# Start-up of the relative-bias rows: head groups reordered on the tensor engine, their PSUM evacuation divided between the scalar and vector engines, and the first sum of squares moved out of the first norm

A Trainium2 kernel in raw Bass, reviewed for correctness before it was run.

## The reference

~~~python
import math
import jax, jax.numpy as jnp
from jax import lax
import numpy as np
D_MODEL = 1024
BATCH = 1
SEQ = 2048
DEPTH = 1
CONV_WIDTH = D_MODEL // 2
CONV_K = 3
HEAD_DIM = 64
N_HEADS = (D_MODEL - CONV_WIDTH) // HEAD_DIM
N_KV_HEADS = 2
GQA_GROUP = N_HEADS // N_KV_HEADS
ATTN_WIDTH = N_HEADS * HEAD_DIM
KV_WIDTH = N_KV_HEADS * HEAD_DIM
WINDOW = 128
BLK = 128
NUM_BUCKETS = 32
MAX_DISTANCE = 128
MAX_EXACT = NUM_BUCKETS // 2
D_FF = 2816
FFN_K = 3
EPS = 1e-6
NEG_INF = -1e30
IN_WIDTH = 3 * CONV_WIDTH + ATTN_WIDTH + 2 * KV_WIDTH
kernel_name = "hybrid_shortconv_swa_sink_convffn"
def rms_norm(x, g):
    xf = x.astype(jnp.float32)
    y = xf * lax.rsqrt(jnp.mean(xf * xf, axis=-1, keepdims=True) + EPS)
    return (y * g.astype(jnp.float32)).astype(x.dtype)
def causal_dwconv(x, w):
    K = w.shape[0]
    S = x.shape[1]
    xp = jnp.pad(x, ((0, 0), (K - 1, 0), (0, 0)))
    y = xp[:, 0:S] * w[0]
    for k in range(1, K):
        y = y + xp[:, k:k + S] * w[k]
    return y
def band_offsets():
    q = jnp.arange(BLK, dtype=jnp.int32)[:, None]
    j = jnp.arange(2 * BLK, dtype=jnp.int32)[None, :]
    return q + BLK - j
def t5_band_bias(rel_table, d):
    n = jnp.maximum(d, 0)
    nf = jnp.maximum(n, 1).astype(jnp.float32)
    large = MAX_EXACT + (jnp.log(nf / MAX_EXACT) / math.log(MAX_DISTANCE / MAX_EXACT)
                         * (NUM_BUCKETS - MAX_EXACT)).astype(jnp.int32)
    large = jnp.minimum(large, NUM_BUCKETS - 1)
    bucket = jnp.where(n < MAX_EXACT, n, large)
    bias = rel_table[bucket].astype(jnp.float32)
    return bias.transpose(2, 0, 1).reshape(N_KV_HEADS, GQA_GROUP, BLK, 2 * BLK)
def band_blocks(t):
    Bn, S = t.shape[0], t.shape[1]
    nb = S // BLK
    tb = t.reshape(Bn, nb, BLK, N_KV_HEADS, HEAD_DIM)
    prev = jnp.pad(tb, ((0, 0), (1, 0), (0, 0), (0, 0), (0, 0)))[:, :-1]
    return jnp.concatenate([prev, tb], axis=2)
def sliding_window_attention(q, k, v, sinks, bias, d):
    Bn, S = q.shape[0], q.shape[1]
    nb = S // BLK
    qb = q.reshape(Bn, nb, BLK, N_KV_HEADS, GQA_GROUP, HEAD_DIM)
    kband = band_blocks(k)
    vband = band_blocks(v)
    scale = HEAD_DIM ** -0.5
    logits = jnp.einsum('bnqhgd,bnkhd->bnhgqk', qb, kband).astype(jnp.float32) * scale + bias
    within = (d >= 0) & (d < WINDOW)
    key_pos = (jnp.arange(nb, dtype=jnp.int32)[:, None, None] - 1) * BLK \
        + jnp.arange(2 * BLK, dtype=jnp.int32)[None, None, :]
    valid = within[None] & (key_pos >= 0)
    logits = jnp.where(valid[None, :, None, None], logits, NEG_INF)
    sink = sinks.astype(jnp.float32).reshape(1, 1, N_KV_HEADS, GQA_GROUP, 1, 1)
    m = jnp.maximum(jnp.max(logits, axis=-1, keepdims=True), sink)
    p = jnp.exp(logits - m)
    denom = jnp.sum(p, axis=-1, keepdims=True) + jnp.exp(sink - m)
    probs = (p / denom).astype(v.dtype)
    out = jnp.einsum('bnhgqk,bnkhd->bnqhgd', probs, vband)
    return out.reshape(Bn, S, ATTN_WIDTH)
def setup_inputs(seed: int = 0) -> dict:
    key = jax.random.key(seed)
    ks = jax.random.split(key, 17)
    f32 = jnp.float32
    def nrm(k, shape, scale):
        return jax.random.normal(k, shape, f32) * scale
    def gain(k, shape):
        return 1.0 + 0.02 * jax.random.normal(k, shape, f32)
    return {
        "x": jax.random.normal(ks[0], (BATCH, SEQ, D_MODEL), f32),
        "norm_mix_g": gain(ks[1], (DEPTH, D_MODEL)),
        "w_in": nrm(ks[2], (DEPTH, D_MODEL, IN_WIDTH), D_MODEL ** -0.5),
        "conv_w": nrm(ks[3], (DEPTH, CONV_K, CONV_WIDTH), CONV_K ** -0.5),
        "q_norm_g": gain(ks[4], (DEPTH, HEAD_DIM)),
        "k_norm_g": gain(ks[5], (DEPTH, HEAD_DIM)),
        "rel_bias_table": nrm(ks[6], (NUM_BUCKETS, N_HEADS), 0.5),
        "sinks": nrm(ks[7], (DEPTH, N_HEADS), 1.0),
        "out_norm_conv_g": gain(ks[8], (DEPTH, CONV_WIDTH)),
        "out_norm_attn_g": gain(ks[9], (DEPTH, ATTN_WIDTH)),
        "w_out": nrm(ks[10], (DEPTH, CONV_WIDTH + ATTN_WIDTH, D_MODEL), (CONV_WIDTH + ATTN_WIDTH) ** -0.5),
        "norm_ffn_g": gain(ks[11], (DEPTH, D_MODEL)),
        "w_up": nrm(ks[12], (DEPTH, D_MODEL, 2 * D_FF), D_MODEL ** -0.5),
        "ffn_conv_w": nrm(ks[13], (DEPTH, FFN_K, 2 * D_FF), FFN_K ** -0.5),
        "ffn_conv_b": nrm(ks[14], (DEPTH, 2 * D_FF), 0.02),
        "w_down": nrm(ks[15], (DEPTH, D_FF, D_MODEL), D_FF ** -0.5),
    }
def reference(x, norm_mix_g, w_in, conv_w, q_norm_g, k_norm_g, rel_bias_table, sinks,
              out_norm_conv_g, out_norm_attn_g, w_out, norm_ffn_g, w_up, ffn_conv_w,
              ffn_conv_b, w_down):
    Bn, S, _ = x.shape
    d = band_offsets()
    bias = t5_band_bias(rel_bias_table, d)
    h = x
    for l in range(DEPTH):
        u = rms_norm(h, norm_mix_g[l])
        proj = jnp.einsum('bsd,de->bse', u, w_in[l])
        c0 = 0
        gate_b = proj[..., c0:c0 + CONV_WIDTH]; c0 += CONV_WIDTH
        gate_c = proj[..., c0:c0 + CONV_WIDTH]; c0 += CONV_WIDTH
        hc = proj[..., c0:c0 + CONV_WIDTH]; c0 += CONV_WIDTH
        q = proj[..., c0:c0 + ATTN_WIDTH]; c0 += ATTN_WIDTH
        k = proj[..., c0:c0 + KV_WIDTH]; c0 += KV_WIDTH
        v = proj[..., c0:c0 + KV_WIDTH]
        y_conv = gate_b * causal_dwconv(gate_c * hc, conv_w[l])
        q = rms_norm(q.reshape(Bn, S, N_HEADS, HEAD_DIM), q_norm_g[l])
        k = rms_norm(k.reshape(Bn, S, N_KV_HEADS, HEAD_DIM), k_norm_g[l])
        v = v.reshape(Bn, S, N_KV_HEADS, HEAD_DIM)
        y_attn = sliding_window_attention(q, k, v, sinks[l], bias, d)
        y = jnp.concatenate([rms_norm(y_conv, out_norm_conv_g[l]),
                             rms_norm(y_attn, out_norm_attn_g[l])], axis=-1)
        h = h + jnp.einsum('bse,ed->bsd', y, w_out[l])
        u = rms_norm(h, norm_ffn_g[l])
        up = jnp.einsum('bsd,df->bsf', u, w_up[l])
        up = causal_dwconv(up, ffn_conv_w[l]) + ffn_conv_b[l]
        g, val = up[..., :D_FF], up[..., D_FF:]
        h = h + jnp.einsum('bsf,fd->bsd', jax.nn.silu(g) * val, w_down[l])
    return h
_drawn_inputs = setup_inputs
def setup_inputs(seed=0):
    import zlib
    import numpy as np
    out = dict(_drawn_inputs(seed))
    spreads = {}
    factors = {'q_norm_g': 5.825,
     'k_norm_g': 4.992,
     'sinks': 181.303,
     'out_norm_conv_g': 56.372,
     'out_norm_attn_g': 54.425,
     'norm_ffn_g': 13.514,
     'ffn_conv_b': 13.788}
    for name, (base, spread) in spreads.items():
        noise = np.random.default_rng([zlib.crc32(name.encode()), seed]).standard_normal(out[name].shape)
        drawn = base * np.exp(spread * noise) if base else spread * noise
        out[name] = __import__('jax').numpy.asarray(drawn.astype(out[name].dtype))
    for name, factor in factors.items():
        out[name] = (out[name] * factor).astype(out[name].dtype)
    return out
~~~

## The kernel before

This version passed the check below.

Parts that the change does not touch are left out, as marked.

~~~python
import math
from contextlib import ExitStack
import numpy as np
import concourse.bass as bass
from concourse import mybir
F32 = mybir.dt.float32
F32R = mybir.dt.float32r
ACT = mybir.ActivationFunctionType
ALU = mybir.AluOpType
LN_EXP_SET, SILU_SET = "natural_log_exp_and_others", "silu_and_others"
AXIS_X = mybir.AxisListType.X
P = 128
D_MODEL, SEQ = 1024, 2048
CONV_WIDTH, ATTN_WIDTH, HEAD_DIM, N_HEADS, N_KV = 512, 512, 64, 8, 2
KV_WIDTH = N_KV * HEAD_DIM
D_FF = 2816
NUM_BUCKETS, MAX_DISTANCE, WINDOW = 32, 128, 128
MAX_EXACT = NUM_BUCKETS // 2
EPS = 1e-6
MASKED = -1e30
T = 512
CHUNKS = SEQ // T
KD = D_MODEL // P
QT = N_HEADS // 2
CT = CONV_WIDTH // P
BLOCKS = T // P
HALVES = 2 * BLOCKS
FT = D_FF // P
PART_A, PART_B = 12, 10
SLOTS = 4
RAW_SLOTS = 2
U_K, U_V, U_Q, U_CONV = 0, 1, 2, 2 + QT
U_OUT = U_CONV + 3 * CT
U_UP_A = U_OUT + KD
U_DOWN_A = U_UP_A + 2 * PART_A
U_UP_B = U_DOWN_A + PART_A * KD // 8
U_DOWN_B = U_UP_B + 2 * PART_B
UNITS = U_DOWN_B + PART_B * KD // 8
T_OUT = U_OUT
T_UP_A = T_OUT + KD
T_DOWN_A = T_UP_A + 2 * PART_A
T_UP_B = T_DOWN_A + KD
T_DOWN_B = T_UP_B + 2 * PART_B
TILES = T_DOWN_B + KD
DOWN_ENDS = {n: sorted({k for k in range(1, n * KD + 1) if k % 8 == 0 or k % n == 0}) for n in (PART_A, PART_B)}
E_DOWN_A = U_DOWN_A
E_UP_B = E_DOWN_A + len(DOWN_ENDS[PART_A])
E_DOWN_B = E_UP_B + 2 * PART_B
EVENTS = E_DOWN_B + len(DOWN_ENDS[PART_B])
# ... lines 50 to 59 left out
ST_MIX, ST_K, ST_Q, ST_ATTN, ST_CONV, ST_FFN = 0, 1, 2, 2 + QT, 3 + QT, 4 + QT
STATS = 5 + QT
N_MIX, N_K, N_Q = 0, KD, KD + 1
NORMED = N_Q + QT
Q_MIX, Q_CONV = 0, KD
Q_FFN = Q_CONV + CT
SQUARES = Q_FFN + KD
BANK_USES = ([(t, 0, t) for t in range(U_CONV)] + [(t, 0, t % 3) for t in range(U_CONV, T_OUT)]
# ... lines 68 to 71 left out
BANKS = 6
USES = [sum(bank == b for _, _, bank in BANK_USES) for b in range(BANKS)]
# ... lines 74 to 78 left out
V_MIX_G, V_FFN_G = 0, KD
V_CONV_G = 2 * KD
V_ATTN_G = V_CONV_G + CT
V_Q_G = V_ATTN_G + QT
V_K_G = V_Q_G + 1
V_CONV_W = V_K_G + 1
V_SINKS = V_CONV_W + 3 * CT
V_FFN = V_SINKS + N_HEADS
V_COLS = V_FFN + FT * 2 * 4
REL = 3 * P
def build_layer(nc, x, weights, vectors, rel_table, fixed, bucket_rows, bias_rows, out):
    ctx = ExitStack()
    with ctx:
        def sb(name, shape, dt=F32):
            return ctx.enter_context(nc.sbuf_tensor(name, shape, dt))
        def sem(name):
            return ctx.enter_context(nc.semaphore(name))
# ... lines 96 to 123 left out
        up = shared[:, 3 * T:5 * T + 4].rearrange("p (n t) -> p n t", n=2)
        bias = sb("bias", [P, N_HEADS, 2 * P])
        vec = sb("vec", [P, V_COLS])
        table = sb("table", [NUM_BUCKETS + 1, N_HEADS])
        fix = sb("fix", [P, 2, P])
        mean_model = sb("mean_model", [P, P])[:, :]
        mean_branch = sb("mean_branch", [P, P])[:, :]
        edge = sb("edge", [P, 1])
        eps = sb("eps", [P, 1])
        top = sb("top", [P, N_HEADS])
        neg_sinks = sb("neg_sinks", [P, N_HEADS])
        head_squares = sb("head_squares", [P, BLOCKS])
        neg_top = sb("neg_top", [P, N_HEADS])
        sink_less = sb("sink_less", [P, N_HEADS])
        sink_exp = sb("sink_exp", [P, 2, N_HEADS])
        denom = sb("denom", [P, 2, N_HEADS])
        identity, mean_head = fix[:, 0, :], fix[:, 1, :]
        table_wide = shared[0:NUM_BUCKETS + 1, 0:N_HEADS * P].rearrange("p (n k) -> p n k", n=N_HEADS)
        buckets = shared[0:NUM_BUCKETS + 1, 2 * T:2 * T + REL]
        rows = h[:, 0:REL * N_HEADS // T, :].rearrange("p k t -> p (k t)").rearrange("p (n m) -> p n m", n=N_HEADS)
        psum = ctx.enter_context(nc.psum_tensor("psum", [P, 8, T], F32))
        S_BANK, PT_BANKS, STAT_BANK = 4, (6, 3), 7
        w_loaded = [sem(f"w_loaded{s}") for s in range(RAW_SLOTS)]
        w_hi_done, w_ready = sem("w_hi_done"), sem("w_ready")
        pe_done = sem("pe_done")
        bank_free = [sem(f"bank_free{b}") for b in range(BANKS)]
        stat_done, stat_read, rstd_ready = sem("stat_done"), sem("stat_read"), sem("rstd_ready")
        qk_square = sem("qk_square")
        square_ready, square_added = sem("square_ready"), sem("square_added")
        normed_ready, hi_done, lo_done = sem("normed_ready"), sem("hi_done"), sem("lo_done")
        v_copied, v_turned, v_ready, tails_moved = sem("v_copied"), sem("v_turned"), sem("v_ready"), sem("tails_moved")
        scores_done, top_ready, exp_done = sem("scores_done"), sem("top_ready"), sem("exp_done")
        turned, pt_first, pt_second = sem("turned"), sem("pt_first"), sem("pt_second")
        pv_done, heads_ready = sem("pv_done"), sem("heads_ready")
        heads_squared = sem("heads_squared")
        heads_turned, heads_hi_done, attn_split = sem("heads_turned"), sem("heads_hi_done"), sem("attn_split")
        c_copied, gated_ready, tap_done, y_ready = sem("c_copied"), sem("gated_ready"), sem("tap_done"), sem("y_ready")
        y_hi_done, conv_split = sem("y_hi_done"), sem("conv_split")
        h_ready, h_hi_done, h_split = sem("h_ready"), sem("h_hi_done"), sem("h_split")
        gate_ready, silu_done = sem("gate_ready"), sem("silu_done")
        product_ready, g_hi_done, g_ready = sem("product_ready"), sem("g_hi_done"), sem("g_ready")
        first_loaded = [sem(f"first_loaded{n}") for n in range(2)]
        x_loaded, out_ready, out_stored = sem("x_loaded"), sem("out_ready"), sem("out_stored")
        consts, vec_loaded = sem("consts"), sem("vec_loaded")
        wide_ready, rows_done, rows_copied = sem("wide_ready"), sem("rows_done"), sem("rows_copied")
        rows_stored, bias_loaded = sem("rows_stored"), sem("bias_loaded")
        sink_ready = sem("sink_ready")
        block = ctx.enter_context(nc.Block())
        @block.sync
        def _(sp):
            def load(unit, slot):
                sp.dma_start(w_raw[:, slot, :], weights[bass.ds(unit, 1), :, :].rearrange("a p n -> p (a n)")) \
                  .then_inc(w_loaded[slot], 16)
            sp.dma_start(table[0:NUM_BUCKETS, :], rel_table).then_inc(vec_loaded, 16)
            sp.dma_start(buckets, bucket_rows).then_inc(vec_loaded, 16)
            sp.dma_start(vec[:, :], vectors).then_inc(vec_loaded, 16)
            sp.dma_start(fix[:, :, :], fixed.rearrange("p (n k) -> p n k", n=2)).then_inc(vec_loaded, 16)
            for n in range(2):
                half = slice(n * KD // 2, (n + 1) * KD // 2)
                sp.dma_start(x_in[:, half, :],
                             x[0:1, :, half.start * T:half.stop * T].rearrange("a p (k t) -> p (a k) t", t=T)) \
                  .then_inc(first_loaded[n], 16)
            for s in range(RAW_SLOTS):
                load(s, s)
            sp.wait_ge(rows_copied, 2)
            sp.dma_start(bias_rows.rearrange("n q m -> q n m"), rows).then_inc(rows_stored, 16)
            for s in range(RAW_SLOTS):
                sp.wait_ge(w_ready, s + 1)
                load(RAW_SLOTS + s, s)
            sp.wait_ge(rows_stored, 16)
            skewed = bias_rows.rearrange("n q m -> n (q m)")[:, P - 1:P - 1 + P * (REL - 1)] \
                              .rearrange("n (q m) -> q n m", m=REL - 1)[:, :, 0:2 * P]
            sp.dma_start(bias[:, :, :], skewed).then_inc(bias_loaded, 16)
            with sp.Fori(2, UNITS // RAW_SLOTS) as i:
                for s in range(RAW_SLOTS):
                    unit = sp.snap(i * RAW_SLOTS + s)
                    sp.wait_ge(w_ready, i * RAW_SLOTS + (s + 1 - RAW_SLOTS))
                    load(unit, s)
            with sp.Fori(1, CHUNKS) as c:
                with sp.Fori(0, UNITS // RAW_SLOTS) as i:
                    for s in range(RAW_SLOTS):
                        unit = sp.snap(i * RAW_SLOTS + s)
                        sp.wait_ge(w_ready, c * UNITS + i * RAW_SLOTS + (s + 1 - RAW_SLOTS))
                        load(unit, s)
        @block.gpsimd
        def _(pool):
            with pool.Fori(0, CHUNKS * UNITS // SLOTS) as i:
                for s in range(SLOTS):
                    pool.wait_ge(w_hi_done, i * SLOTS + (s + 1))
                    pool.tensor_tensor(w_lo[:, s, :], w_raw[:, s % RAW_SLOTS, :], w_hi[:, s, :].bitcast(F32),
                                       ALU.subtract).then_inc(w_ready, 1)
        @block.tensor
        def _(pe):
            def product(bank, free, pairs, middle=None, event=True):
                pe.wait_ge(bank_free[bank], free)
                seen = None
                for n, (unit, name, k, last_use, a_hi, a_lo, waits) in enumerate(pairs):
                    if name != seen:
                        pe.wait_ge(w_ready, unit + 1)
                        seen = name
                    for s, v in waits:
# ... lines 225 to 229 left out
                    pe.matmul(psum[:, bank, :], hi, a_lo, start=False, stop=False)
                    mm = pe.matmul(psum[:, bank, :], lo, a_hi, start=False, stop=end)
                    if last_use or (end and event):
                        mm.then_inc(pe_done, 1)
                    if middle and n == len(pairs) // 2 - 1:
                        middle()
# ... lines 236 to 249 left out
            def head_statistic(c):
                pe.wait_ge(heads_squared, c * BLOCKS + BLOCKS)
                pe.wait_ge(stat_read, c * STATS + ST_ATTN)
                for i in range(BLOCKS):
                    mm = pe.matmul(psum[:, STAT_BANK, i * P:(i + 1) * P],
                                   head_squares[:, i:i + 1].broadcast_to([P, P]), identity, start=True, stop=True)
                mm.then_inc(stat_done, 1)
            def statistic(c, index, ready, value, mean, squares):
                pe.wait_ge(ready, value)
                if not (isinstance(c, int) and c == 0 and index == 0):
                    pe.wait_ge(stat_read, c * STATS + index)
                pe.matmul(psum[:, STAT_BANK, :], mean, squares, start=True, stop=True).then_inc(stat_done, 1)
            def qk_statistic(c, n):
                statistic(c, ST_K + n, qk_square, c * (1 + QT) + (n + 1), mean_head, square[:, 0, :])
            def turn_v(c):
                pe.wait_ge(v_copied, c + 1)
                for b in range(BLOCKS):
                    mm = pe.transpose(psum[:, PT_BANKS[0], b * P:(b + 1) * P], v_t[:, b * P:(b + 1) * P], identity)
                mm.then_inc(v_turned, 1)
            def score(c, m):
                i, hf = m // 2, m % 2
# ... lines 271 to 274 left out
                for n in range(2):
                    p = 2 * hf + n
                    for e in range(2):
                        rows = slice(e * HEAD_DIM, (e + 1) * HEAD_DIM)
                        o = psum[:, S_BANK + e, n * 2 * P:(n + 1) * 2 * P]
                        qh, ql = (g[rows, KD + p, i * P:(i + 1) * P] for g in (g_hi, g_lo))
                        kh, kl = (k[rows, i * P:(i + 2) * P] for k in (k_hi, k_lo))
                        pe.matmul(o, qh, kh, start=True, stop=False)
                        pe.matmul(o, qh, kl, start=False, stop=False)
                        mm = pe.matmul(o, ql, kh, start=False, stop=True)
                mm.then_inc(scores_done, 1)
            def turn_probs(c, m):
                pe.wait_ge(exp_done, c * HALVES + (m + 1))
# ... lines 288 to 292 left out
                for e in range(2):
                    for n in range(2):
                        for kt in range(2):
                            at = 2 * n + kt
                            mm = pe.transpose(psum[:, PT_BANKS[e], at * P:(at + 1) * P],
                                              scores[:, 2 * e + n, kt * P:(kt + 1) * P], identity)
                    mm.then_inc(turned, 1)
            def weigh_values(c, m):
                i, hf = m // 2, m % 2
# ... lines 302 to 307 left out
                for e in range(2):
                    for n in range(2):
                        at = (4 * hf + 2 * e + n) * HEAD_DIM
                        for kt in range(2):
                            mm = pe.matmul(psum[:, STAT_BANK, at:at + HEAD_DIM],
                                           probs_t[:, e, (2 * n + kt) * P:(2 * n + kt + 1) * P],
                                           v_sb[:, i + kt, e * HEAD_DIM:(e + 1) * HEAD_DIM],
                                           start=kt == 0, stop=kt == 1)
                mm.then_inc(pv_done, 1)
            def turn_heads(c, i):
                pe.wait_ge(heads_ready, c * BLOCKS + (i + 1))
                pe.wait_ge(pt_first, c * HALVES + min(2 * i + 3, HALVES))
                for p in range(QT):
                    mm = pe.transpose(psum[:, PT_BANKS[0], p * P:(p + 1) * P], heads[:, p * P:(p + 1) * P], identity)
                mm.then_inc(heads_turned, 1)
            def attention_step(c, m):
                if 2 <= m < HALVES + 2:
# ... lines 325 to 345 left out
            def chunk(c, last):
                def unit(n):
                    return c * UNITS + n
                projection(c, U_K, unit(U_K), U_K, u_hi, u_lo, first=(lo_done, c * NORMED + N_MIX))
                projection(c, U_V, unit(U_V), U_V, u_hi, u_lo, middle=lambda: qk_statistic(c, 0))
                projection(c, U_Q, unit(U_Q), U_Q, u_hi, u_lo, middle=lambda: turn_v(c))
                for p in range(1, QT):
                    projection(c, U_Q + p, unit(U_Q + p), U_Q + p, u_hi, u_lo,
                               middle=lambda p=p: qk_statistic(c, p))
                projection(c, U_CONV, unit(U_CONV), U_CONV, u_hi, u_lo, middle=lambda: qk_statistic(c, QT))
                for m in range(3 * CT - 1):
                    projection(c, U_CONV + 1 + m, unit(U_CONV + 1 + m), U_CONV + 1 + m, u_hi, u_lo,
                               middle=(lambda: turn_heads(c, m // 2 - 2)) if m >= 4 and m % 2 == 0 else None)
                    attention_step(c, m)
                branch_part(c, 0, 1, False)
                head_statistic(c)
                branch_part(c, 1, 1, False)
                branch_part(c, 2, 1, False)
                statistic(c, ST_CONV, square_added, c * SQUARES + Q_FFN, mean_branch, square_sum[:, :])
                for d in range(KD):
                    if d >= 3:
                        branch_part(c, d, 1, False)
                    branch_part(c, d, 0, True)
                for n in range(4):
                    projection(c, T_UP_A + n, unit(U_UP_A + n), U_UP_A + n, u_hi, u_lo,
                               first=(h_split, c * KD) if n == 0 else None,
                               middle=None if n != 1 else lambda: statistic(
                                   c, ST_FFN, square_added, c * SQUARES + SQUARES, mean_model, square_sum[:, :]))
                up_projection(c, T_UP_A, U_UP_A, PART_A, start=1)
                down_projection(c, T_DOWN_A, U_DOWN_A, PART_A, 0)
                up_projection(c, T_UP_B, U_UP_B, PART_B)
                nxt = c + 1
                down_projection(c, T_DOWN_B, U_DOWN_B, PART_B, PART_A,
                                None if last else lambda: statistic(nxt, ST_MIX, square_added,
                                                                    nxt * SQUARES + Q_CONV, mean_model,
                                                                    square_sum[:, :]))
            pe.wait_ge(consts, 2)
            pe.wait_ge(vec_loaded, 64)
            pe.wait_ge(wide_ready, 1)
            for n in range(N_HEADS):
                mm = pe.matmul(psum[:, n, 0:REL], table_wide[:, n, :], buckets, start=True, stop=True)
            mm.then_inc(rows_done, 1)
            pe.wait_ge(rows_copied, 2)
            statistic(0, ST_MIX, square_added, Q_CONV, mean_model, square_sum[:, :])
            with pe.Fori(0, CHUNKS - 1) as c:
                chunk(c, False)
            chunk(CHUNKS - 1, True)
        @block.scalar
        def _(act):
            state = [0]
            def split_to(c, n):
                while state[0] < n:
                    u = state[0]
                    before = unit_end(u - SLOTS) if u >= SLOTS else unit_end(u - SLOTS + UNITS) - EVENTS
                    split_one(u, c * (UNITS // RAW_SLOTS) * 16 + 16 * (u // RAW_SLOTS + 1),
                              c * EVENTS + (before + 1))
                    state[0] += 1
            def split_one(name, loads, used):
                slot, raw = name % SLOTS, name % RAW_SLOTS
                act.wait_ge(w_loaded[raw], loads)
                if used is not None:
                    act.wait_ge(pe_done, used)
                act.activation(w_hi[:, slot, :], w_raw[:, raw, :], ACT.Copy).then_inc(w_hi_done, 1)
            def root_of(c, index, used, into=rstd, scale=1.0):
                act.wait_ge(stat_done, c * STATS + (index + 1))
                if used is not None:
                    act.wait_ge(*used)
                act.activation(into[:, :], psum[:, STAT_BANK, :], ACT.Ln, bias=eps[:, :], scale=scale) \
                   .then_inc(stat_read, 1)
                act.drain()
                act.activation(into[:, :], into[:, :], ACT.Exp, scale=-0.5).then_inc(rstd_ready, 1)
            def round_tile(c, n, target):
                act.wait_ge(normed_ready, c * NORMED + (n + 1))
                act.activation(target, normed[:, n % 2, :], ACT.Copy).then_inc(hi_done, 1)
            def done(c, tile):
                act.wait_ge(pe_done, c * EVENTS + (tile_end(tile) + 1))
            def load_x(c):
                act.dma_start(x_in[:, :, :], x[bass.ds(c, 1), :, :].rearrange("a p (k t) -> p (a k) t", k=KD)) \
                   .then_inc(x_loaded, 16)
            def qk_square_of(c, n, tile):
                done(c, tile)
# ... lines 427 to 437 left out
            def attention_step(c, m):
                if 1 <= m < HALVES + 1:
                    act.wait_ge(turned, c * 2 * HALVES + 2 * m)
                    act.activation(probs_t[:, 1, :], psum[:, PT_BANKS[1], :], ACT.Copy).then_inc(pt_second, 1)
                if m >= 3 and m % 2 == 1 and m < HALVES + 2:
                    i = m // 2 - 1
                    act.wait_ge(heads_turned, c * BLOCKS + (i + 1))
                    for p in range(QT):
                        gain = vec[:, V_ATTN_G + p:V_ATTN_G + p + 1]
                        hi = act.activation(g_hi[:, CT + p, i * P:(i + 1) * P],
                                            psum[:, PT_BANKS[0], p * P:(p + 1) * P], ACT.Copy, scale=gain)
                    hi.then_inc(heads_hi_done, 1)
                if m < HALVES:
# ... lines 451 to 456 left out
            def conv_step(c, n):
                j, kind = n // 3, n % 3
                if kind == 0:
                    done(c, U_CONV + n)
                    if j >= 1:
                        act.wait_ge(gated_ready, c * CT + j)
                    act.activation(gate_c, psum[:, bank_of(U_CONV + n), :], ACT.Copy).then_inc(c_copied, 1)
                if kind == 1:
                    act.wait_ge(gated_ready, c * CT + (j + 1))
                    if j >= 1:
                        act.wait_ge(y_ready, c * CT + j)
                    w = V_CONV_W + 3 * j + 2
                    act.activation(conv, gated[:, j, 2:2 + T], ACT.Copy, scale=vec[:, w:w + 1]).then_inc(tap_done, 1)
            def up_phase(c, tile0, unit0, part, f0):
                with act.Fori(0, part // 2) as i:
                    for e in range(2):
# ... lines 473 to 481 left out
                        act.activation(g_hi[:, bass.ds(i * 2 + e, 1), :].rearrange("p a t -> p (a t)"),
                                       product32, ACT.Copy).then_inc(g_hi_done, 1)
                state[0] += 2 * part
            def chunk(c, last):
# ... lines 486 to 490 left out
                act.wait_ge(tails_moved, c + 1)
                act.activation(v_t, psum[:, bank_of(U_V), :], ACT.Copy).then_inc(v_copied, 1)
                root_of(c, ST_K, (normed_ready, c * NORMED + N_K))
                round_tile(c, N_K, k_hi[:, P:P + T])
# ... lines 495 to 497 left out
                act.activation(v_sb[:, 1:1 + BLOCKS, :],
                               psum[:, PT_BANKS[0], :].rearrange("p (b d) -> p b d", b=BLOCKS), ACT.Copy) \
                   .then_inc(v_ready, 1)
                for p in range(QT):
# ... lines 502 to 507 left out
                for m in range(3 * CT - 1):
# ... lines 509 to 511 left out
                    if (1 + m) % 3 == 2:
                        j = (1 + m) // 3
                        act.wait_ge(y_ready, c * CT + (j + 1))
                        gain = vec[:, V_CONV_G + j:V_CONV_G + j + 1]
                        act.activation(g_hi[:, j, :], normed[:, j % 2, :], ACT.Copy, scale=gain).then_inc(y_hi_done, 1)
                        square_tile(c, Q_CONV + j, normed[:, j % 2, :])
                root_of(c, ST_ATTN, None, rstd_attn, 1.0 / ATTN_WIDTH)
                root_of(c, ST_CONV, (normed_ready, c * NORMED + NORMED))
                for d in range(KD):
                    split_to(c, U_OUT + d + 4)
                    act.wait_ge(h_ready, c * KD + (d + 1))
                    gain = vec[:, V_FFN_G + d:V_FFN_G + d + 1]
                    act.activation(u_hi[:, d, :], h[:, d, :], ACT.Copy, scale=gain).then_inc(h_hi_done, 1)
                    square_tile(c, Q_FFN + d, h[:, d, :])
                if not last:
# ... lines 527 to 533 left out
                split_to(c, U_UP_B + 3)
                up_phase(c, T_UP_B, U_UP_B, PART_B, PART_A)
                act.preload_act_table_set(LN_EXP_SET)
                split_to(c, U_DOWN_B + 3)
                if not last:
                    norm_mix_with_splits(c)
                for d in range(KD):
                    split_to(c, min(U_DOWN_B + (d * PART_B) // 8 + 4, UNITS if last else UNITS + 3))
                    if d % 4 == 3:
                        act.wait_ge(out_ready, c * KD + (d + 1))
                        lo = d - 3
                        act.dma_start(out[bass.ds(c, 1), :, lo * T:(lo + 4) * T].rearrange("a p n -> p (a n)"),
                                      h[:, lo:lo + 4, :].rearrange("p k t -> p (k t)")).then_inc(out_stored, 16)
                if not last:
                    split_to(c, UNITS + 3)
            def square_tile(c, n, tile):
                if not (isinstance(c, int) and c == 0 and n < 2):
                    act.wait_ge(square_added, c * SQUARES + (n - 1))
                act.activation(square[:, n % 2, :], tile, ACT.Square).then_inc(square_ready, 1)
            def norm_mix_with_splits(c):
                nxt = c + 1
                act.wait_ge(x_loaded, nxt * 16)
                for k in range(KD):
                    square_tile(nxt, Q_MIX + k, x_in[:, k, :])
                split_to(c, U_DOWN_B + 6)
                root_of(nxt, ST_MIX, (g_ready, nxt * FT))
                for k in range(KD):
                    if k % 2 == 0:
                        split_to(c, U_DOWN_B + -(-(3 + k // 2) * PART_B // 8) + 2)
                    round_tile(nxt, N_MIX + k, u_hi[:, k, :])
            act.preload_act_table_set(LN_EXP_SET)
            act.wait_ge(consts, 2)
            for k in range(KD):
                if k % (KD // 2) == 0:
                    act.wait_ge(first_loaded[k // (KD // 2)], 16)
                square_tile(0, Q_MIX + k, x_in[:, k, :])
                if k == KD - 2:
                    act.wait_ge(rows_done, 1)
                    for n in range(2):
                        heads_of = slice(n * N_HEADS // 2, (n + 1) * N_HEADS // 2)
                        act.activation(rows[:, heads_of, :], psum[:, heads_of, 0:REL], ACT.Copy) \
                           .then_inc(rows_copied, 1)
            split_one(0, 16, None)
            root_of(0, ST_MIX, None)
            for k in range(KD):
                round_tile(0, N_MIX + k, u_hi[:, k, :])
                if k in (1, 5):
                    u = 1 + k // 4
                    split_one(u, 16 * (u // RAW_SLOTS + 1), None)
            with act.Fori(0, CHUNKS - 1) as c:
                chunk(c, False)
            chunk(CHUNKS - 1, True)
            act.wait_ge(out_stored, CHUNKS * 2 * 16 + 1)
        @block.vector
        def _(dve):
            def add_squares(c, first, n):
                for t in range(n):
                    dve.wait_ge(square_ready, c * SQUARES + (first + t + 1))
                    add_square(first + t, t)
            def add_square(n, t):
                if t == 0:
                    dve.tensor_copy(square_sum[:, :], square[:, n % 2, :]).then_inc(square_added, 1)
                else:
                    dve.tensor_tensor(square_sum[:, :], square_sum[:, :], square[:, n % 2, :], ALU.add) \
                       .then_inc(square_added, 1)
                dve.drain()
            def scale_tile(c, n, tile, gain):
                return dve.scalar_tensor_tensor(normed[:, n % 2, :], tile, vec[:, gain:gain + 1], rstd[:, :],
                                                ALU.mult, ALU.mult).then_inc(normed_ready, 1)
            def rest_of(c, n, hi, lo):
                dve.wait_ge(hi_done, c * NORMED + (n + 1))
                dve.tensor_tensor(lo, normed[:, n % 2, :], hi.bitcast(F32), ALU.subtract).then_inc(lo_done, 1)
            def normalise(c, first, tiles, gain0, his, los):
                for t, tile in enumerate(tiles):
                    scale_tile(c, first + t, tile, gain0 + t)
                    if t >= 1:
                        rest_of(c, first + t - 1, his[t - 1], los[t - 1])
                        dve.drain()
                rest_of(c, first + len(tiles) - 1, his[-1], los[-1])
                dve.drain()
            def norm_mix(c):
                add_squares(c, Q_MIX, KD)
                dve.wait_ge(rstd_ready, c * STATS + (ST_MIX + 1))
                normalise(c, N_MIX, [x_in[:, k, :] for k in range(KD)], V_MIX_G,
                          [u_hi[:, k, :] for k in range(KD)], [u_lo[:, k, :] for k in range(KD)])
            def norm_mix_beside_down(c):
                nxt = c + 1
                add_squares(nxt, Q_MIX, KD)
                for d in range(3):
                    add_to_h(c, T_DOWN_B, d, out_ready)
                dve.wait_ge(rstd_ready, nxt * STATS + (ST_MIX + 1))
                for d in range(3, KD):
                    ks = range(2 * (d - 3), min(2 * (d - 2), KD))
                    if ks:
                        normalise(nxt, N_MIX + ks[0], [x_in[:, k, :] for k in ks], V_MIX_G + ks[0],
                                  [u_hi[:, k, :] for k in ks], [u_lo[:, k, :] for k in ks])
                    add_to_h(c, T_DOWN_B, d, out_ready)
            def norm_qk(c, n, tile, gain, hi, lo):
                dve.wait_ge(rstd_ready, c * STATS + (ST_K + n + 1))
                scale_tile(c, N_K + n, psum[:, bank_of(tile), :], gain)
                dve.drain()
                dve.sem_inc(bank_free[bank_of(tile)], 1)
                rest_of(c, N_K + n, hi, lo)
                dve.drain()
            def softmax(c, m):
                hf = m % 2
                at = slice(4 * hf, 4 * hf + 4)
                dve.wait_ge(scores_done, c * HALVES + (m + 1))
                if m == 0:
                    dve.wait_ge(bias_loaded, 16)
                dve.scalar_tensor_tensor(scores.rearrange("p n k -> p (n k)"),
                                         psum[:, S_BANK:S_BANK + 2, :].rearrange("p n k -> p (n k)"),
                                         HEAD_DIM ** -0.5, bias[:, at, :].rearrange("p n k -> p (n k)"),
                                         ALU.mult, ALU.add)
                dve.drain()
                if m < 2:
                    dve.tensor_scalar(scores[:, :, 0:P], scores[:, :, 0:P], edge[:, :], None, ALU.add)
                    dve.drain()
# ... lines 652 to 660 left out
            def divide_heads(c, i):
# ... lines 662 to 668 left out
                if i >= 1:
                    dve.wait_ge(heads_squared, c * BLOCKS + i)
                    dve.wait_ge(heads_turned, c * BLOCKS + i)
                dve.tensor_tensor(heads.rearrange("p (n d) -> p n d", n=N_HEADS),
                                  psum[:, STAT_BANK, :].rearrange("p (n d) -> p n d", n=N_HEADS),
                                  total.rearrange("p (n o) -> p n o", o=1).broadcast_to([P, N_HEADS, HEAD_DIM]),
                                  ALU.mult).then_inc(heads_ready, 1)
            def conv_taps(c, j):
# ... lines 677 to 801 left out
                dve.wait_ge(out_stored, c * 32 + 1)
                for d in range(KD):
                    out_tile(c, d)
                    if d >= 1:
                        split_h(c, d - 1)
                split_h(c, KD - 1)
                up_phase(c, T_UP_A, PART_A, 0)
                for d in range(KD):
                    add_to_h(c, T_DOWN_A, d)
                up_phase(c, T_UP_B, PART_B, PART_A)
                if last:
                    for d in range(KD):
                        add_to_h(c, T_DOWN_B, d, out_ready)
                else:
                    norm_mix_beside_down(c)
            dve.memset(mean_model, 1.0 / D_MODEL)
            dve.memset(mean_branch, 1.0 / CONV_WIDTH)
            dve.memset(edge[:, :], MASKED)
            dve.memset(eps[:, :], EPS)
            dve.memset(k_hi[:, T:T + P].bitcast(F32), 0.0)
            dve.memset(k_lo[:, T:T + P].bitcast(F32), 0.0)
            dve.memset(v_sb[:, BLOCKS, :], 0.0)
            dve.memset(up_tail[:, :, :, :], 0.0)
            dve.memset(gated[:, :, 0:2], 0.0)
            dve.drain()
            dve.sem_inc(pe_done, 1)
            dve.sem_inc(out_stored, 1)
            for b in range(BANKS):
                dve.sem_inc(bank_free[b], 1)
            dve.sem_inc(consts, 2)
            dve.wait_ge(vec_loaded, 64)
            dve.memset(table[NUM_BUCKETS:NUM_BUCKETS + 1, :], 1.0)
            dve.tensor_scalar(neg_sinks[:, :], vec[:, V_SINKS:V_SINKS + N_HEADS], -1.0, None, ALU.mult)
            dve.drain()
            dve.tensor_copy(table_wide, table[:, :].rearrange("p (n o) -> p n o", o=1)
                            .broadcast_to([NUM_BUCKETS + 1, N_HEADS, P])).then_inc(wide_ready, 1)
            norm_mix(0)
            with dve.Fori(0, CHUNKS - 1) as c:
                chunk(c, False)
            chunk(CHUNKS - 1, True)
def relative_buckets():
    a = np.zeros((NUM_BUCKETS + 1, REL), np.float32)
    for m in range(REL):
        d = 2 * P - 1 - m
        if 0 <= d < WINDOW:
            b = d
            if d >= MAX_EXACT:
                b = MAX_EXACT + int(math.log(d / MAX_EXACT) / math.log(MAX_DISTANCE / MAX_EXACT)
                                    * (NUM_BUCKETS - MAX_EXACT))
            a[min(b, NUM_BUCKETS - 1), m] = 1.0
        else:
            a[NUM_BUCKETS, m] = MASKED
    return a
def lay_out(a):
    a = {k: np.asarray(v) for k, v in a.items()}
    pairs = [n for p in range(QT) for n in (p, p + QT)]
    scored = [2 * f + n + QT * e for f in range(2) for e in range(2) for n in range(2)]
    x = a["x"][0].reshape(CHUNKS, T, KD, P).transpose(0, 3, 2, 1).reshape(CHUNKS, P, KD * T)
    def units(w, order):
        k, n = w.shape
        return w.reshape(k // P, P, n // P, P).transpose(2, 1, 0, 3)[order].reshape(len(order), P, k)
    w_in = a["w_in"][0]
    q0 = 3 * CONV_WIDTH
    q = w_in[:, q0:q0 + ATTN_WIDTH].reshape(D_MODEL, N_HEADS, HEAD_DIM)[:, pairs].reshape(D_MODEL, ATTN_WIDTH)
    w_in = np.concatenate([w_in[:, :q0], q, w_in[:, q0 + ATTN_WIDTH:]], axis=1)
    first = 3 * CT + QT
    order = [first, first + 1] + [3 * CT + p for p in range(QT)]
    for j in range(CT):
        order += [CT + j, 2 * CT + j, j]
    w_out = a["w_out"][0]
    w_attn = w_out[CONV_WIDTH:].reshape(N_HEADS, HEAD_DIM, D_MODEL)[scored].reshape(ATTN_WIDTH, D_MODEL)
    w_out = np.concatenate([w_out[:CONV_WIDTH], w_attn])
    w_up, w_down = a["w_up"][0], a["w_down"][0]
# ... lines 875 to 884 left out
    taps = np.concatenate([a["ffn_conv_w"][0], a["ffn_conv_b"]]).reshape(4, 2, FT, P)
    attn_g = a["out_norm_attn_g"][0].reshape(N_HEADS, HEAD_DIM)[scored].reshape(-1)
    vectors = np.concatenate([
        columns(a["norm_mix_g"][0]), columns(a["norm_ffn_g"][0]), columns(a["out_norm_conv_g"][0]), columns(attn_g),
        columns(np.tile(a["q_norm_g"][0], 2)), columns(np.tile(a["k_norm_g"][0], 2)), conv,
        np.broadcast_to(a["sinks"][0][scored], (P, N_HEADS)),
        taps.transpose(3, 2, 1, 0).reshape(P, FT * 8)], axis=1)
    same_head = np.kron(np.eye(2), np.ones((HEAD_DIM, HEAD_DIM))) / HEAD_DIM
# ... lines 893 to 896 left out
def kernel(**inputs):
# ... lines 898 to 901 left out
    args = [nc.dram_tensor(n, a.shape, F32, kind="ExternalInput").ap() for n, a in arrays.items()]
    bias_rows = nc.dram_tensor("bias_rows", (N_HEADS, P, REL), F32, kind="Internal").ap()
    out = nc.dram_tensor("out", (CHUNKS, P, KD * T), F32, kind="ExternalOutput").ap()
# ... lines 905 to 908 left out
~~~

## The change

The change shortens the critical path before the first chunk. The bias-row matmuls now run for heads 4 to 7 first, so the scalar engine can empty banks 4 to 7 and free the statistics bank while the tensor engine still fills banks 0 to 3. The vector engine empties banks 0 to 3 after it has summed the first squares. The first mean-square matmul waits only for the upper half, and the chunk loop waits for the lower half. Each half has its own semaphore, because two engines now do the copying.

~~~diff
--- before.py
+++ after.py
@@ -164,9 +164,10 @@
         product_ready, g_hi_done, g_ready = sem("product_ready"), sem("g_hi_done"), sem("g_ready")
         first_loaded = [sem(f"first_loaded{n}") for n in range(2)]
         x_loaded, out_ready, out_stored = sem("x_loaded"), sem("out_ready"), sem("out_stored")
         consts, vec_loaded = sem("consts"), sem("vec_loaded")
-        wide_ready, rows_done, rows_copied = sem("wide_ready"), sem("rows_done"), sem("rows_copied")
+        wide_ready, rows_done = sem("wide_ready"), sem("rows_done")
+        first_rows_copied, last_rows_copied = sem("first_rows_copied"), sem("last_rows_copied")
         rows_stored, bias_loaded = sem("rows_stored"), sem("bias_loaded")
         sink_ready = sem("sink_ready")
         block = ctx.enter_context(nc.Block())
         @block.sync
@@ -184,9 +185,10 @@
                              x[0:1, :, half.start * T:half.stop * T].rearrange("a p (k t) -> p (a k) t", t=T)) \
                   .then_inc(first_loaded[n], 16)
             for s in range(RAW_SLOTS):
                 load(s, s)
-            sp.wait_ge(rows_copied, 2)
+            sp.wait_ge(first_rows_copied, 1)
+            sp.wait_ge(last_rows_copied, 1)
             sp.dma_start(bias_rows.rearrange("n q m -> q n m"), rows).then_inc(rows_stored, 16)
             for s in range(RAW_SLOTS):
                 sp.wait_ge(w_ready, s + 1)
                 load(RAW_SLOTS + s, s)
@@ -381,13 +383,15 @@
                                                                     square_sum[:, :]))
             pe.wait_ge(consts, 2)
             pe.wait_ge(vec_loaded, 64)
             pe.wait_ge(wide_ready, 1)
-            for n in range(N_HEADS):
-                mm = pe.matmul(psum[:, n, 0:REL], table_wide[:, n, :], buckets, start=True, stop=True)
-            mm.then_inc(rows_done, 1)
-            pe.wait_ge(rows_copied, 2)
+            for heads_of in (range(4, 8), range(4)):
+                for n in heads_of:
+                    mm = pe.matmul(psum[:, n, 0:REL], table_wide[:, n, :], buckets, start=True, stop=True)
+                mm.then_inc(rows_done, 1)
+            pe.wait_ge(last_rows_copied, 1)
             statistic(0, ST_MIX, square_added, Q_CONV, mean_model, square_sum[:, :])
+            pe.wait_ge(first_rows_copied, 1)
             with pe.Fori(0, CHUNKS - 1) as c:
                 chunk(c, False)
             chunk(CHUNKS - 1, True)
         @block.scalar
@@ -566,14 +570,11 @@
             for k in range(KD):
                 if k % (KD // 2) == 0:
                     act.wait_ge(first_loaded[k // (KD // 2)], 16)
                 square_tile(0, Q_MIX + k, x_in[:, k, :])
-                if k == KD - 2:
+                if k == KD - 3:
                     act.wait_ge(rows_done, 1)
-                    for n in range(2):
-                        heads_of = slice(n * N_HEADS // 2, (n + 1) * N_HEADS // 2)
-                        act.activation(rows[:, heads_of, :], psum[:, heads_of, 0:REL], ACT.Copy) \
-                           .then_inc(rows_copied, 1)
+                    act.activation(rows[:, 4:8, :], psum[:, 4:8, 0:REL], ACT.Copy).then_inc(last_rows_copied, 1)
             split_one(0, 16, None)
             root_of(0, ST_MIX, None)
             for k in range(KD):
                 round_tile(0, N_MIX + k, u_hi[:, k, :])
@@ -611,9 +612,8 @@
                         dve.drain()
                 rest_of(c, first + len(tiles) - 1, his[-1], los[-1])
                 dve.drain()
             def norm_mix(c):
-                add_squares(c, Q_MIX, KD)
                 dve.wait_ge(rstd_ready, c * STATS + (ST_MIX + 1))
                 normalise(c, N_MIX, [x_in[:, k, :] for k in range(KD)], V_MIX_G,
                           [u_hi[:, k, :] for k in range(KD)], [u_lo[:, k, :] for k in range(KD)])
             def norm_mix_beside_down(c):
@@ -834,8 +834,11 @@
             dve.tensor_scalar(neg_sinks[:, :], vec[:, V_SINKS:V_SINKS + N_HEADS], -1.0, None, ALU.mult)
             dve.drain()
             dve.tensor_copy(table_wide, table[:, :].rearrange("p (n o) -> p n o", o=1)
                             .broadcast_to([NUM_BUCKETS + 1, N_HEADS, P])).then_inc(wide_ready, 1)
+            add_squares(0, Q_MIX, KD)
+            dve.wait_ge(rows_done, 2)
+            dve.tensor_copy(rows[:, 0:4, :], psum[:, 0:4, 0:REL]).then_inc(first_rows_copied, 1)
             norm_mix(0)
             with dve.Fori(0, CHUNKS - 1) as c:
                 chunk(c, False)
             chunk(CHUNKS - 1, True)
~~~

## The check

The check is the build for the chip, then a run in the instruction-level simulator with its race detector on. The run must end, and the outputs must be finite and agree with the reference within bounds. The ways it can end:

A. it passes
B. a data race: two accesses to the same memory (SBUF, PSUM or DRAM) that nothing orders, a PSUM bank conflict among them
C. a semaphore race: a wait that different increments can meet, or an increment or clear that is not ordered with a wait and can change what the wait sees
D. deadlock or hang: instructions wait on each other for ever, whether the build finds the cycle, the simulator stops, or the run times out
E. NaN or inf turns up in an output or on the way
F. wrong values: finite, but they differ from the reference by more than the check allows
G. a read of memory that was never written or still holds another tile's data, or an access out of bounds
H. the build refuses the kernel: no space, an operand or instruction that the hardware rules do not allow, or a check of the builder such as low-precision accumulation
I. the chip stops the program with an error

## The review, before the run

**PSUM banks 4–7.** PE writes heads 4..7 first, and the first `mm.then_inc(rows_done, 1)` sits on head 7. ACT reads `psum[:, 4:8, 0:REL]` after `act.wait_ge(rows_done, 1)`. PE increments `rows_done` in program order, so value 1 can only mean that heads 4..7 are complete. While ACT reads banks 4–7, PE writes only banks 0–3, so no bank is shared. The next writer of bank 7 is `statistic(0, ST_MIX, ...)`, behind `pe.wait_ge(last_rows_copied, 1)`.

**PSUM banks 0–3.** DVE reads them after `dve.wait_ge(rows_done, 2)`, which is the increment on head 3. The next writers are the projections in `chunk`, behind `pe.wait_ge(first_rows_copied, 1)`, placed before the `Fori`. The one PE write between is the statistic in bank 7, which ACT alone then reads. DVE in banks 0–3 meets nobody.

**`rows` (aliases `h`, 6 tiles of 512 = 8 × 384).** ACT writes columns 1536..3071 and DVE writes 0..1535, which are disjoint. The SP store waits for both semaphores. Later writes to `h` by `out_tile` come after softmax's `bias_loaded` wait. That wait follows `rows_stored`, so the chain still holds.

**`table_wide` and `buckets` in `shared`.** This place deserves the least trust. ACT used to know that all eight matmuls had ended before it went on; now it knows only four.
- Between that wait and its next PE wait, ACT writes, besides its half of `rows` (in `h`), `square` (tiles 6, 7) and `w_hi` through `split_one(0, 16, None)`.
- `square` was already written beside these matmuls before the change, so it cannot share their bytes.
- `w_hi` has four slots of 1024 columns, live in every phase. That is too large and too long-lived for `shared`, whose visible extent is 5T+4 columns. Its allocation lies in lines left out.
- `root_of` waits for `stat_done`, which PE raises after all eight matmuls.
- DVE writes `normed` after `rows_done` 2. After ACT's wait, while heads 0 to 3 still run, GpSimd writes only `w_lo`, and SP only `w_raw`.

**Semaphore counts.**
- `rows_done`: two increments, one engine; waits at 1 (ACT) and 2 (DVE).
- `first_rows_copied`: one increment by DVE; SP and PE wait for 1.
- `last_rows_copied`: one increment by ACT; SP and PE wait for 1.
- Separate semaphores mean that increments from two engines cannot stand in for each other.
- `square_added`: `add_squares(0, Q_MIX, KD)` still gives 8, and the statistic waits for `Q_CONV` = 8.

**Deadlock.** DVE raises `wide_ready` before `add_squares`, so PE can run its eight matmuls without further waits. ACT at k = 5 has issued squares 0..5. Its squares wait for `square_added` n−1, which DVE supplies as it consumes them. ACT then waits for `rows_done` 1, which depends only on `wide_ready`, `consts` and `vec_loaded`. DVE needs squares 6 and 7 next, and ACT issues them after its copy. DVE then waits for `rows_done` 2, with no dependence on ACT. PE's statistic needs `last_rows_copied` and eight squares, both available. `norm_mix(0)` then waits for `rstd_ready`, which follows. SP holds further weight loads until both copies are done, and neither copy needs a weight.

**`norm_mix` without its sum.** The visible call is `norm_mix(0)`, with `add_squares` now ahead of it. Later chunks use `norm_mix_beside_down`, which keeps its own `add_squares`. A second caller in omitted DVE lines would break counts, but the chunk's last branch already covers every later chunk.

**Same-engine hazards on DVE.** `add_square` drains each time. The copy reads PSUM and writes `rows`, neither touched by the adjacent DVE instructions.

**Operand rules and numerics.** DVE may read PSUM (the Trainium skill's "PSUM — Partial Sum Buffer" page), and this copy has one PSUM input with fp32 on both sides. ACT already made four-bank reads of this form. Each matmul output is 384 columns, inside one bank. The values are the same copies as before, including −1e30. The loops cover all eight heads and both slices match the groups. No unwritten PSUM column is read.

Chances: A 93%, B 2.5%, C 1%, D 1%, E 0.3%, F 0.7%, G 0.5%, H 0.8%, I 0.2%.

Forecast: A

## The result

The version passed the check.

## Why

The change holds because each PSUM half has its own producer count, its own consumer and its own release, and because the waits between the engines form no cycle.

**Banks 4 to 7.** The tensor engine takes `range(4, 8)` first, so the first increment of `rows_done` comes from head 7. The Trainium skill's page "TensorE: Matmul & The Clock Gate" says that matmuls complete in program order, so that one increment covers heads 4 to 6 as well. The scalar engine copies after `act.wait_ge(rows_done, 1)` while the tensor engine fills banks 0 to 3. Had the groups run in the other order, the same wait would have let the scalar engine read banks still being written (not run).

**Bank 7 as the statistics bank.** For this first statistic `statistic` skips its `stat_read` wait. The guard is `pe.wait_ge(last_rows_copied, 1)`, which keeps the statistic from overwriting head 7's rows before they are copied.

**Banks 0 to 3.** The vector engine copies after `dve.wait_ge(rows_done, 2)`. The setup already raises every `bank_free[b]` by 1, so a wait for that first count says nothing about this copy. The explicit guard is `pe.wait_ge(first_rows_copied, 1)` before the loop. Without it, protection would rest on the copy preceding the vector engine's later signals from `norm_mix(0)`. Whether the detector would accept that is not run.

**`rows`.** The halves are columns 0 to 1535 and 1536 to 3071 of the six tiles of `h`. The store on the sync queue waits for both semaphores, so it cannot read a half that is not yet copied. Waiting for one alone would have left the other half's order to chance or to an indirect chain (not run).

**No cycle.** On the vector engine, the `table_wide` copy that raises `wide_ready` stands before `add_squares(0, Q_MIX, KD)`. On the scalar engine, the wait for `rows_done` stands after square 5 and before squares 6 and 7. The vector engine therefore waits for squares 6 and 7, the scalar engine for the first four matmuls, and the tensor engine, before those matmuls, only for `consts`, `vec_loaded` and `wide_ready`, none of which needs a square. With `add_squares` ahead of the `wide_ready` copy, the three would have waited for each other for ever (not run). Leaving the old single increment of `rows_done` would have held the vector engine at its wait for 2 (not run).

**Square counts.** `add_squares` moved out of `norm_mix` and stands once before `norm_mix(0)`, so `square_added` still gains 8, which is `Q_CONV`. Leaving it in both places would have added 8 more and let later waits pass early (not run).

**Operands.** The scalar engine can now reach `split_one(0, 16, None)` while heads 0 to 3 still read `table_wide` and `buckets`. The pass under the race detector is evidence that `w_hi` does not share their bytes; the allocation itself is among the lines left out.

The evidence does not show whether the start became faster. It also does not separate the guards that are strictly needed from those that another chain would cover, since no run with a wait removed is shown.

## On a chip

The simulator pass leaves open whether the reordered start saves time on a chip, since no timing is shown. The skill's PSUM page says that two engines in one bank and quadrant at once raise an error and spoil data; by the code every such pair here is ordered by a semaphore, but no chip run is shown.

## The review in hindsight

The forecast was right. The deciding step was to follow each bank from writer to reader to next writer with its own count: `rows_done` 1 and 2 on the producer side, `last_rows_copied` and `first_rows_copied` on the release side. The deadlock trace was equally useful, because it placed `wide_ready` before `add_squares` and the scalar copy before squares 6 and 7.

It also found the less obvious consequence, that the scalar engine now knows of only four finished matmuls when it moves on, and listed what it writes in that window. The argument about `w_hi` there rests on size and lifetime against the "visible extent" of `shared`. That is an inference, since the extent in use is not the allocation, and the review said that the allocation lies in omitted lines. The pass supports it.

One point was left unsaid: the setup pre-increments `bank_free`, so a wait for their first count gives the new vector copy no protection, and the wait before the loop is the one that states the order directly.

## What to carry to other kernels

When one evacuation of PSUM is divided between two engines, follow each bank separately: which increment proves its matmuls finished, which engine reads it, and which wait holds back its next writer. Check that the group order on the tensor engine matches the count each reader waits for, and that semaphores credited in advance are not mistaken for protection. When a sum or a copy moves earlier in an engine's queue, place it against the signals that engine must already have raised for the others. Then list what an engine writes once its wait has been weakened.
